# A change to a kernel

A Trainium2 kernel in Tile. Each change is traced through the code before it is run; then its result is given, and at the end why.

## The inputs

From the reference program:

~~~python
D_MODEL = 1024
BATCH = 1
SEQ = 1024
DEPTH = 1
N_META = 16
Q_BLOCK = 128
N_DIFF_HEADS = 4
DIFF_QK_DIM = 64
DIFF_V_DIM = 2 * DIFF_QK_DIM
DIFF_WIDTH = N_DIFF_HEADS * DIFF_V_DIM
N_SB_HEADS = 8
SB_HEAD_DIM = 64
SB_WIDTH = N_SB_HEADS * SB_HEAD_DIM
MIX_WIDTH = DIFF_WIDTH + SB_WIDTH
PROJ_SIZES = (
    N_DIFF_HEADS * 2 * DIFF_QK_DIM,
    N_DIFF_HEADS * 2 * DIFF_QK_DIM,
    N_DIFF_HEADS * DIFF_V_DIM,
    N_SB_HEADS * SB_HEAD_DIM,
    N_SB_HEADS * SB_HEAD_DIM,
    N_SB_HEADS * SB_HEAD_DIM,
)
PROJ_WIDTH = sum(PROJ_SIZES)
D_FF = 2816
CONV_WIDTH = 3
EPS = 1e-6
kernel_name = "hymba_diffattn_stickbreaking_convffn"
_drawn_inputs = setup_inputs
def setup_inputs(seed: int = 0) -> dict:
    key = jax.random.key(seed)
    ks = jax.random.split(key, 16)
    f32 = jnp.float32
    nrm = lambda k, shape, s: jax.random.normal(k, shape, f32) * s
    return {
        "x": nrm(ks[0], (BATCH, SEQ, D_MODEL), 1.0),
        "meta_tokens": nrm(ks[1], (N_META, D_MODEL), 1.0),
        "g_attn": 1.0 + nrm(ks[2], (DEPTH, D_MODEL), 0.02),
        "w_in": nrm(ks[3], (DEPTH, D_MODEL, PROJ_WIDTH), D_MODEL ** -0.5),
        "lam_q1": nrm(ks[4], (DEPTH, DIFF_QK_DIM), 0.1),
        "lam_k1": nrm(ks[5], (DEPTH, DIFF_QK_DIM), 0.1),
        "lam_q2": nrm(ks[6], (DEPTH, DIFF_QK_DIM), 0.1),
        "lam_k2": nrm(ks[7], (DEPTH, DIFF_QK_DIM), 0.1),
        "g_diff": 1.0 + nrm(ks[8], (DEPTH, DIFF_V_DIM), 0.02),
        "g_sb": 1.0 + nrm(ks[9], (DEPTH, SB_HEAD_DIM), 0.02),
        "w_out": nrm(ks[10], (DEPTH, MIX_WIDTH, D_MODEL), MIX_WIDTH ** -0.5),
        "g_ffn": 1.0 + nrm(ks[11], (DEPTH, D_MODEL), 0.02),
        "w_up": nrm(ks[12], (DEPTH, D_MODEL, 2 * D_FF), D_MODEL ** -0.5),
        "conv_w": nrm(ks[13], (DEPTH, CONV_WIDTH, 2 * D_FF), CONV_WIDTH ** -0.5),
        "conv_b": nrm(ks[14], (DEPTH, 2 * D_FF), 0.01),
        "w_down": nrm(ks[15], (DEPTH, D_FF, D_MODEL), D_FF ** -0.5),
        "g_final": 1.0 + nrm(jax.random.fold_in(key, 99), (D_MODEL,), 0.02),
    }
def setup_inputs(seed=0):
    import zlib
    import numpy as np
    out = dict(_drawn_inputs(seed))
    spreads = {}
    factors = {'lam_k1': 3.76,
     'lam_q2': 3.955,
     'g_diff': 5.873,
     'g_sb': 4.522,
     'g_ffn': 4.637,
     'conv_b': 8.0,
     'g_final': 2.858}
    for name, (base, spread) in spreads.items():
        noise = np.random.default_rng([zlib.crc32(name.encode()), seed]).standard_normal(out[name].shape)
        drawn = base * np.exp(spread * noise) if base else spread * noise
        out[name] = __import__('jax').numpy.asarray(drawn.astype(out[name].dtype))
    for name, factor in factors.items():
        out[name] = (out[name] * factor).astype(out[name].dtype)
    return out
~~~

## The kernel

This version passes the check below. Parts that the changes do not touch are left out, as marked.

~~~python
from contextlib import ExitStack
import concourse.bass as bass
import concourse.tile as tile
from concourse import mybir
from concourse._compat import with_exitstack
from concourse.masks import make_identity
F32 = mybir.dt.float32
F32R = mybir.dt.float32r
BF16 = mybir.dt.bfloat16
I32 = mybir.dt.int32
AF = mybir.ActivationFunctionType
ALU = mybir.AluOpType
PSUM = bass.MemoryType.PSUM
DRAM = bass.MemoryType.DRAM
P = 128
D = 1024
SEQ = 1024
META = 16
L = SEQ + META
KT = D // P
NT = SEQ // P
TOK0 = META - 2
NQ = L - TOK0
DFF = 2816
NF = DFF // P
N_DIFF = 4
UNITS = 2 * N_DIFF
LAM_INIT = 0.8 - 0.6
EPS = 1e-6
NEG = -1.0e32
MAGIC = 1597463007.0
HALF = SEQ // 2
SUB = HALF // 2
PLAIN = 3
N_ROWS = 4
N_PAIRS = (NF - N_ROWS) // 2
G_PAIRS = 3
ENTRIES = 12
STAGED = 8
EARLY = 7
B_EARLY = 0
TL = True
A_BUFS = 7
ORDER = ((3, 0), (2, 0), (3, 1), (2, 1), (1, 0), (0, 0), (1, 1), (0, 1))
LATE_TILES = (5, 6, 7, 8)
EARLY_TILES = (3, 4, 0, 1, 2)
OUT_A, OUT_B, OUT_C = range(0, 3), range(3, 6), range(6, 8)
COL = 0.4219
UNIT_D = 21014.0
UNIT_S = 28514.0
PROJ_NS = 32500.0
OUT_NS = 28000.0
AHEAD = 0.05
WINDOW = 6000.0
S_AHEAD = 2
N_LATE = 12
AHEAD_OUT = 2
LOAD_NS = 4000.0
BEHIND = 2
def f(ap):
    return ap.bitcast(F32)
def tok_span(t):
    return (0, META) if t == 0 else (META + P * (t - 1), P)
def q_span(t):
    return (0, 2) if t == 0 else (2 + P * (t - 1), P)
def even_chunks(n, most):
    k = -(-n // most)
    out, at = [], 0
    for i in range(k):
        w = -(-(n - at) // (k - i))
        w += w % 2
        w = min(w, n - at)
        out.append((at, w))
        at += w
    return out
@with_exitstack
def hybrid_block(ctx: ExitStack, tc: tile.TileContext, x, meta, g_attn, w_in, lq1, lk1, lq2, lk2,
                 g_diff, g_sb, w_out, g_ffn, w_up, conv_w, conv_b, w_down, g_final, out):
    nc = tc.nc
    const = ctx.enter_context(tc.tile_pool(name="const", bufs=1))
    banks = ctx.enter_context(ExitStack())
    psum = banks.enter_context(tc.tile_pool(name="psum", bufs=2, space=PSUM))
    dram = ctx.enter_context(tc.tile_pool(name="dram", bufs=1, space=DRAM))
    def bank(tag):
        return psum.tile([P, 512], F32, tag=tag, name=f"ps_{tag}", bufs=2)
    nc.scalar.preload_act_table_set("natural_log_exp_and_others")
    ident = const.tile([P, P], F32, name="ident")
    make_identity(nc, ident)
    eps = const.tile([P, 1], F32, name="eps")
    nc.vector.memset(eps, EPS)
    one_d = const.tile([P, 1], F32, name="one_d")
    nc.vector.memset(one_d, 1.0 / 128.0)
    one_s = const.tile([P, 2], F32, name="one_s")
# ... lines 94 to 96 left out
    gd = const.tile([P, 1], F32, name="gd")
    gs = const.tile([P, 1], F32, name="gs")
    lam2 = const.tile([P, 2], F32, name="lam2")
    lam = const.tile([P, 1], F32, name="lam")
    cw = const.tile([P, 2 * NF, 3], F32, name="cw")
    cb = const.tile([P, 2 * NF], F32, name="cb")
    def small_inputs():
        lams = pr.tile([P, 6, 64], F32, tag="s", name="lams", bufs=3)
        lam4, lamp = lams[:, 0:4], lams[:, 4:6]
        for i, v in enumerate((lq1, lk1, lq2, lk2)):
            nc.sync.dma_start(lam4[:, i, :], v.broadcast_to([P, 64]))
        nc.sync.dma_start(gd, g_diff)
        nc.sync.dma_start(gs[0:64], g_sb)
        nc.sync.dma_start(gs[64:128], g_sb)
        nc.sync.dma_start(cw, conv_w)
        nc.sync.dma_start(cb, conv_b)
        nc.vector.tensor_scalar(gd, gd, 1.0 - LAM_INIT, None, op0=ALU.mult)
        nc.vector.tensor_tensor(lamp, lam4[:, 0::2, :], lam4[:, 1::2, :], op=ALU.mult)
        nc.vector.tensor_reduce(lam2, lamp, axis=mybir.AxisListType.X, op=ALU.add)
        nc.scalar.activation(lam2, lam2, AF.Exp)
        nc.vector.tensor_tensor(lam, lam2[:, 0:1], lam2[:, 1:2], op=ALU.subtract)
        nc.vector.tensor_scalar(lam, lam, -1.0, -LAM_INIT, op0=ALU.mult, op1=ALU.add)
    def rstd(pool, ss, n, tag):
        w = pool.tile([P, 4], F32, tag=tag, name=tag, bufs=4)
        l, y, m, u = (w[:n, i : i + 1] for i in range(4))
        nc.scalar.activation(l, ss, AF.Ln, bias=eps[:n], scale=1.0 / D)
        nc.scalar.activation(y, l, AF.Exp, scale=-0.5)
        nc.vector.tensor_scalar(m, ss, 1.0 / D, EPS, op0=ALU.mult, op1=ALU.add)
        nc.vector.tensor_scalar(u, m, y, y, op0=ALU.mult, op1=ALU.mult)
        nc.vector.tensor_scalar(u, u, -0.5, 1.5, op0=ALU.mult, op1=ALU.add)
        nc.vector.tensor_scalar(m, u, y, None, op0=ALU.mult)
        return m
    def rsqrt_cols(pool, src, scale, n, cols, tag, eps=None):
        w = pool.tile([P, 3, cols], F32, tag=tag, name=tag, bufs=3)
        m, y, u = (w[:n, i, :] for i in range(3))
        if eps is None:
            nc.vector.tensor_scalar(m, src, scale, EPS, op0=ALU.mult, op1=ALU.add)
        else:
            nc.vector.tensor_tensor(m, src, eps, op=ALU.add)
        nc.vector.tensor_scalar(y.bitcast(I32), m.bitcast(I32), 1, None, op0=ALU.logical_shift_right)
        nc.vector.tensor_scalar(y.bitcast(I32), y.bitcast(I32), -1.0, MAGIC, op0=ALU.mult, op1=ALU.add)
        for _ in range(3):
# ... lines 139 to 142 left out
    def transpose_half(src, n, places, tag):
        ps = bank(tag)
        v = ps.rearrange("p (a b) -> p a b", b=P)
        for j in range(4):
            nc.tensor.transpose(v[:, j, :n], src[:n, j * P : (j + 1) * P], ident[:n, :n])
        for hi, lo, c0, r0 in places:
            w = n - r0
            nc.scalar.copy(hi[:, :, c0 : c0 + w], v[:, :, r0:n])
            nc.vector.tensor_tensor(lo[:, :, c0 : c0 + w], v[:, :, r0:n], f(hi)[:, :, c0 : c0 + w], op=ALU.subtract)
    def transpose_split(src, n, places, tags):
        for half in range(2):
            ks = slice(half * 4, half * 4 + 4)
            transpose_half(src[:, 512 * half : 512 * half + 512], n,
                           [(hi[:, ks], lo[:, ks], c0, r0) for hi, lo, c0, r0 in places], tags[half])
    merged = dram.tile([UNITS, P, 2, NQ], F32, name="merged")
    y_rows = dram.tile([NT + 1, P, D], F32, name="y_rows")
    gated = dram.tile([N_ROWS, P, SEQ], F32, name="gated")
    blocks = dram.tile([N_PAIRS, 7, P, HALF], F32, name="blocks")
    down_sums = dram.tile([N_PAIRS, 2, P, D], F32, name="down_sums")
    left, left_out, right, right_a, right_b = (ExitStack() for _ in range(5))
    pw = ctx.enter_context(tc.tile_pool(name="pw", bufs=1, side="left"))
    pl = left.enter_context(tc.tile_pool(name="pl", bufs=1, side="left"))
    pn = ctx.enter_context(tc.tile_pool(name="pn", bufs=1, side="right"))
    pr = right.enter_context(tc.tile_pool(name="pr", bufs=1, side="right"))
    pk_odd = right_a.enter_context(tc.tile_pool(name="pk_odd", bufs=1, side="right"))
    pk_even = right_b.enter_context(tc.tile_pool(name="pk_even", bufs=1, side="right"))
    xT_hi = pl.tile([P, KT, L], F32R, name="xT_hi")
    xT_lo = pl.tile([P, KT, L], F32R, name="xT_lo")
    gains = []
    rows = {}
    def spread_gains():
        row = pr.tile([1, D], F32, tag="aT", name="g_attn_row", bufs=3)
        nc.sync.dma_start(row, g_attn)
        one = pr.tile([1, P], F32, tag="vT", name="one_row", bufs=2)
        nc.vector.memset(one, 1.0)
        for h in range(2):
            ps = bank("tr")
            nc.tensor.matmul(ps, one, row[:, 512 * h : 512 * h + 512], start=True, stop=True)
            gains.append(ps)
    def load_rows(ts_):
        for t in ts_:
            tag, bufs = ("a", A_BUFS) if t < A_BUFS else ("s", 3)
            rows[t] = pr.tile([P, D], F32, tag=tag, name="xt", bufs=bufs)
            nc.sync.dma_start(rows[t][: tok_span(t)[1]], meta if t == 0 else x[P * (t - 1) : P * t, :])
    def first_norm(t):
        t0, n = tok_span(t)
        xt = rows[t]
        ss = pr.tile([P, 1], F32, tag="ss", name="ss", bufs=4)
        junk = pn.tile([P, D], BF16, tag="yb", name="junk")
        nc.scalar.activation(junk[:n], xt[:n], AF.Square, accum_out=ss[:n])
        r = rstd(pr, ss[:n], n, "rs")
        for h, tag in enumerate(("s", "av")):
            hs, ks = slice(512 * h, 512 * h + 512), slice(4 * h, 4 * h + 4)
            nc.vector.scalar_tensor_tensor(xt[:n, hs], xt[:n, hs], r, gains[h][:n], op0=ALU.mult, op1=ALU.mult)
            transpose_half(xt[:, hs], n, [(xT_hi[:, ks], xT_lo[:, ks], t0, 0)], tag)
    table = pr.tile([P, L], F32, name="table")
    def fill_table():
        iota = pr.tile([P, L], I32, tag="s", name="iota", bufs=3)
        nc.gpsimd.iota(iota, pattern=[[1, L]], base=-(L - P), channel_multiplier=-1)
        nc.vector.tensor_copy(table, iota)
        nc.gpsimd.affine_select(table, table, pattern=[[-1, L]], compare_op=ALU.is_ge, fill=NEG, base=L - P, channel_multiplier=1)
    def w_in_tiles():
        for u in range(UNITS):
            i0 = u if u < N_DIFF else 3 * N_DIFF + (u - N_DIFF)
            for i in (i0 + N_DIFF, i0, i0 + 2 * N_DIFF):
                yield w_in[i]
        for u in range(AHEAD_OUT):
            yield w_out[P * u : P * (u + 1), :]
    raw_turn = [0]
    def raw_tile():
        t = pw.tile([P, D], F32, tag=f"raw{raw_turn[0] % 2}", name="raw")
        if 2 * N_PAIRS in sums_at or not sums_at:
            raw_turn[0] += 1
        return t
    sums_at = []
    def down_blocks(src, p, h):
        return [src(p, r).rearrange("p (c x) -> p c x", c=2)[:, :, SUB * h : SUB * h + SUB] for r in range(2)]
    def down_sums_piece():
        if not sums_at:
            sums_at.append(0)
            sums_at.append(None)
        step, b = sums_at
        if step == 2 * N_PAIRS:
            return
        p, h = divmod(step, 2)
        if b is None:
            b = pw.tile([P, 4, SUB], F32, tag=f"raw{1 - raw_turn[0] % 2}", name="down_b")
            for r, s in enumerate(down_blocks(lambda p, r: w_down[P * (N_ROWS + 2 * p + r) : P * (N_ROWS + 2 * p + r + 1), :], p, h)):
                nc.sync.dma_start(b[:, 2 * r : 2 * r + 2], s)
            sums_at[1] = b
            return
        b11, b12, b21, b22 = (b[:, i] for i in range(4))
        nc.gpsimd.tensor_tensor(b11, b12, b11, op=ALU.subtract)
        nc.gpsimd.tensor_tensor(b12, b22, b12, op=ALU.subtract)
        nc.gpsimd.tensor_tensor(b22, b22, b11, op=ALU.subtract)
        nc.gpsimd.tensor_tensor(b21, b21, b22, op=ALU.subtract)
        for r, d in enumerate(down_blocks(lambda p, r: down_sums[p, r], p, h)):
            nc.sync.dma_start(d, b[:, 2 * r : 2 * r + 2])
        sums_at[:] = step + 1, None
    def load_w(src):
        raw = raw_tile()
        nc.sync.dma_start(raw, src)
        if len(w_taken) == 2:
            both = pk_odd.tile([P, 2, D], F32R, tag="k", name="w_v0")
            hi, lo = both[:, 0], both[:, 1]
        else:
            hi = pw.tile([P, D], F32R, tag="wh", name="wh", bufs=2)
            lo = pw.tile([P, D], F32R, tag="wl", name="wl", bufs=2)
        w_taken.append(1)
        nc.scalar.copy(hi, raw)
        nc.gpsimd.tensor_tensor(lo, raw, f(hi), op=ALU.subtract)
        return hi, lo
    w_src, w_ready, w_taken = w_in_tiles(), [], []
    def load_next_w():
        for src in w_src:
            w_ready.append(load_w(src))
            break
    def take_w():
        while len(w_ready) < 2 and len(w_taken) < 3 * UNITS + AHEAD_OUT:
            load_next_w()
        return w_ready.pop(0)
    def proj_pieces(ps, hi, lo, c0, w):
        for kt in range(KT):
            for i, (a, b) in enumerate(((hi, xT_hi), (hi, xT_lo), (lo, xT_hi))):
                nc.tensor.matmul(ps[:, :w], a[:, kt * P : (kt + 1) * P], b[:, kt, c0 : c0 + w],
                                 start=(kt == 0 and i == 0), stop=(kt == KT - 1 and i == 2))
            yield 3 * w * COL
    def evac_stack(ps, dst, c0, w, scale):
        cs = slice(c0, c0 + w)
        for r, s in ((slice(0, 64), 0), (slice(64, 128), 1)):
            nc.scalar.activation(dst[r, s, cs], ps[r, :w], AF.Copy, scale=scale)
        for r, s, q in ((slice(0, 64), 0, slice(64, 128)), (slice(64, 128), 1, slice(0, 64))):
            nc.vector.scalar_tensor_tensor(dst[q, s, cs], ps[r, :w], scale, f(dst)[r, s, cs], op0=ALU.mult, op1=ALU.subtract)
    def project_kq(what, hi_lo, dst, u, c0, w):
        ps = bank("mm")
        yield from proj_pieces(ps, *hi_lo, c0 + (0 if what == "k" else TOK0), w)
        if u:
            down_sums_piece()
        evac_stack(ps, dst, c0, w, 2.0 ** (2 * u - 1) if what == "k" and u < N_DIFF else 1.0)
    def project_v(hi_lo, g, u):
        c0 = tok_span(g[0])[0]
        w = tok_span(g[-1])[0] + tok_span(g[-1])[1] - c0
        vT = pr.tile([P, 400], F32, tag="vT", name="vT", bufs=2)
        ps = bank("mm")
        yield from proj_pieces(ps, *hi_lo, c0, w)
        if u:
            down_sums_piece()
        nc.scalar.copy(vT[:, :w], ps[:, :w])
        return g, c0, vT
    def put_meta_values(src, v, diff):
        if diff:
            v0 = v[:, 0, 0, :]
            nc.gpsimd.memset(f(v0)[:80], 0.0)
            nc.scalar.copy(v0[:META], src[:, 0])
            nc.vector.tensor_tensor(v0[64 : 64 + META], src[:, 0], f(v0)[:META], op=ALU.subtract)
        else:
            v0 = v[:, 0]
            nc.gpsimd.memset(f(v0)[:48], 0.0)
            s4 = v0[:META].rearrange("p h (e d) -> p h e d", d=64)
            nc.scalar.copy(s4[:, :, 0, :], src[:, 0])
            nc.vector.tensor_tensor(s4[:, :, 1, :], src[:, 0], f(s4)[:, :, 0, :], op=ALU.subtract)
        nc.gpsimd.tensor_copy(v0[32 : 32 + META], f(v0)[:META])
    def put_values(g, c0, vT, v, diff):
        for ts_ in (g,) if g[0] else ((0,), g[1:]):
            ps = bank("tr")
            pv = ps.rearrange("p (a b) -> p a b", b=P)
            n = tok_span(ts_[0])[1]
            for j, tt in enumerate(ts_):
                t0 = tok_span(tt)[0] - c0
                nc.tensor.transpose(pv[:n, j, :], vT[:, t0 : t0 + n], ident)
            m = len(ts_)
            kk = slice(ts_[0], ts_[0] + m)
            src = pv[:n, :m, :]
            if diff:
                d_hi, d_lo = v[:n, kk, 0, :], v[:n, kk, 1, :]
            else:
                s4 = v[:n, kk].rearrange("p k h (e d) -> p k h e d", d=64)
                d_hi, d_lo = s4[:, :, :, 0, :], s4[:, :, :, 1, :]
                src = src.rearrange("p k (h d) -> p k h d", d=64)
            if ts_ == (0,):
                put_meta_values(src, v, diff)
                continue
            nc.scalar.copy(d_hi, src)
            nc.vector.tensor_tensor(d_lo, src, f(d_hi), op=ALU.subtract)
    units = {}
    done = {"scored": 0, "weighed": 0, "jobs": 0}
    def first_unit():
        kz = pk_even.tile([P, 2, L], F32R, tag="k", name="kz")
        qz = pk_even.tile([P, 2, NQ], F32R, tag="q", name="qz")
        v = pk_even.tile([P, NT + 1, 2, P], F32R, tag="v", name="v")
        load_rows((0, 1))
        spread_gains()
        load_rows((2,))
        load_next_w()
        load_rows((3,))
        load_next_w()
        load_rows((4, 5, 6))
        copied = None
        for i, g in enumerate(((0, 1, 2), (3, 4, 5), (6, 7, 8))):
            for t in g:
                first_norm(t)
            if i == 0:
                wk, wq = w_ready
                w_ready.clear()
                load_next_w()
                load_rows((7, 8))
            k0 = tok_span(g[0])[0]
            w = tok_span(g[-1])[0] + P - k0
            yield from project_kq("k", wk, kz, 0, k0, w)
            q0 = max(0, k0 - TOK0)
            yield from project_kq("q", wq, qz, 0, q0, w - (k0 + TOK0 if i == 0 else 0))
            if i == 2:
                units[0] = {"k": kz, "q": qz}
            if i == 0:
                wv = w_ready.pop()
                small_inputs()
                fill_table()
            fresh = yield from project_v(wv, g, 0)
            if copied:
                put_values(*copied, v, True)
                yield 300.0
            copied = fresh
        put_values(*copied, v, True)
        units[0]["v"] = v
        yield 300.0
    def project(u):
        diff = u < N_DIFF
        pk = pk_odd if u % 2 else pk_even
        yield lambda: u < 2 or done["scored"] >= u - 1
        kz = pk.tile([P, 2, L], F32R, tag="k", name="kz")
        qz = pk.tile([P, 2, NQ], F32R, tag="q", name="qz")
        wk = take_w()
        wq = take_w()
        for c0, w in even_chunks(L, 512):
            yield from project_kq("k", wk, kz, u, c0, w)
        wv = take_w()
        for c0, w in even_chunks(NQ, 512):
            yield from project_kq("q", wq, qz, u, c0, w)
        units[u] = {"k": kz, "q": qz}
        yield lambda: u < 2 or done["weighed"] >= u - 1
        v = pk.tile([P, NT + 1, 2, P], F32R, tag="v", name="v")
        copied = None
        for g in ((0, 1, 2, 3), (4, 5, 6), (7, 8)):
            fresh = yield from project_v(wv, g, u)
            if copied:
                put_values(*copied, v, diff)
                yield 327.0
            copied = fresh
        put_values(*copied, v, diff)
        units[u]["v"] = v
        yield 218.0
    pe_last = [None]
    def score_bank(t, m, i, z):
        qz, qs, kz, cq = z
        c, n = q_span(t)
        c0, w = even_chunks(META + P * t, 512)[i]
        wide = 256 if t == 1 else w
        ps = bank("s")
        nc.tensor.matmul(ps[:n, :wide], qz[:, m, c : c + n], kz[:, m, c0 : c0 + wide], start=True, stop=False)
        pe_last[0] = nc.tensor.matmul(ps[:n, :wide], qs[:, m, c - cq : c - cq + n], kz[:, m, c0 : c0 + wide], start=False, stop=True)
        return ps, c0, w, 2 * wide * COL
    def a_tile():
        return pr.tile([P, L], F32, tag="a", name="a", bufs=A_BUFS)
    def s_tile():
        return pr.tile([P, L + 1], F32, tag="s", name="s", bufs=3)
    sums = {}
    def diff_tile(t, u, z, found):
        n = q_span(t)[1]
        keys = META + P * t
        tab0 = L - keys if t else L - P - TOK0
        es = [a_tile(), s_tile()]
        s0 = sums[u][:n, t : t + 1]
        st = pr.tile([P, 8], F32, tag="st", name="st", bufs=4)
        s1, ratio = st[:n, 6:7], st[:n, 7:8]
        for m in range(2):
            s = es[m]
            least = 3.0e38
            for i in range(len(even_chunks(keys, 512))):
                ps, c0, w, cost = score_bank(t, m, i, z)
                at = st[:n, 3 * m + i : 3 * m + i + 1]
                nc.vector.tensor_tensor_reduce(
                    s[:n, c0 : c0 + w], ps[:n, :w], table[:n, tab0 + c0 : tab0 + c0 + w],
                    scale=-(2.0 ** (-2 * (u + 1))), scalar=least, op0=ALU.add, op1=ALU.min, accum_out=at)
                least = at
# ... lines 427 to 432 left out
    def stick_tile(t, m, z, found):
# ... lines 434 to 445 left out
        for dst, fill in ((s, 1.0), (b, 0.0)):
            nc.gpsimd.affine_select(dst[:n, d0 : d0 + dn], dst[:n, d0 : d0 + dn], pattern=[[-1, dn]], compare_op=ALU.is_gt,
                                    fill=fill, base=off, channel_multiplier=1)
        nc.gpsimd.memset(s[:n, keys : keys + 1], 1.0)
        rev = slice(keys - 1, None, -1)
        nc.vector.tensor_tensor_scan(s[:n, rev], s[:n, rev], s[:n, rev], 1.0, op0=ALU.mult, op1=ALU.bypass)
        (nc.gpsimd if t else nc.vector).tensor_tensor(b[:n, :keys], b[:n, :keys], s[:n, 1 : keys + 1], op=ALU.mult)
        found.append((t, b))
    jobs = []
    for u in range(UNITS):
        todo = [(c, m) for c, m in ORDER if m == 0 or u >= N_DIFF]
        for c, m in todo:
            ts_ = [2 * c + 1, 2 * c + 2] if c else [0, 1, 2]
            jobs.append({"u": u, "c": c, "m": m, "ts": ts_, "cq": q_span(ts_[0])[0], "w": sum(q_span(t)[1] for t in ts_),
                         "tiles": [], "scored": False, "last": (c, m) == todo[-1]})
    def score_strand():
        swapped = {}
        for job in jobs:
            u, cq, w = job["u"], job["cq"], job["w"]
            kz, qz = units[u]["k"], units[u]["q"]
            if u < N_DIFF and u not in sums:
                sums[u] = pr.tile([P, NT + 1], F32, tag="sums", name="sums", bufs=2)
                nc.gpsimd.memset(sums[u], 1.0)
            if (u, cq) not in swapped:
                qs = pr.tile([P, 2, 258], F32R, tag="qs", name="qs", bufs=3)
                nc.sync.dma_start(f(qs)[0:64, :, :w], f(qz)[64:128, :, cq : cq + w])
                nc.sync.dma_start(f(qs)[64:128, :, :w], f(qz)[0:64, :, cq : cq + w])
                swapped[u, cq] = qs
            z = (qz, swapped[u, cq], kz, cq)
            for t in job["ts"]:
                if u < N_DIFF:
                    yield from diff_tile(t, u, z, job["tiles"])
                else:
                    yield from stick_tile(t, job["m"], z, job["tiles"])
            job["scored"] = True
            if job["last"]:
                done["scored"] = u + 1
            yield 0.0
    pending = []
    def rounds_of(job):
        last = job["tiles"][-1][0]
        if job["tiles"][0][0] == 0:
            return [(0,), (1,), (2,)]
        return [(k, k + 1) for k in range(1, last - 1, 2)] + [(last, last - 1), (0,)]
    def turn(job, ks):
        tiles, cq, w, diff = job["tiles"], job["cq"], job["w"], job["u"] < N_DIFF
        ps = bank("tr")
        aT = pr.tile([P, 2, 512], F32R, tag="aT", name="aT", bufs=3)
        first = []
        for j, kt in enumerate(ks):
            kk0, kn = tok_span(kt)
            for t, a in tiles:
                if kt <= t:
                    qq, qn = q_span(t)
                    at = j * w + qq - cq
                    first.append(at)
                    pe_last[0] = nc.tensor.transpose(ps[:kn, at : at + qn], a[:qn, kk0 : kk0 + kn], ident[:qn, :qn])
        f0, end = min(first), w * len(ks)
        if ks == (0,):
            nc.gpsimd.memset(f(aT)[: job["meta"], 0, :w], 0.0)
            nc.scalar.copy(aT[:META, 0, :w], ps[:META, :w])
            nc.vector.tensor_tensor(aT[32 : 32 + META, 0, :w], ps[:META, :w], f(aT)[:META, 0, :w], op=ALU.subtract)
            if diff:
                nc.gpsimd.tensor_copy(aT[64 : 64 + META, 0, :w], f(aT)[:META, 0, :w])
        else:
            if f0:
                nc.gpsimd.memset(f(aT)[:kn, :, :f0], 0.0)
            nc.scalar.copy(aT[:kn, 0, f0:end], ps[:kn, f0:end])
            nc.vector.tensor_tensor(aT[:kn, 1, f0:end], ps[:kn, f0:end], f(aT)[:kn, 0, f0:end], op=ALU.subtract)
        pending.append((job, ks, aT))
        return 109.0 * len(first)
    def multiply():
        job, ks, aT = pending.pop(0)
        w, head, diff = job["w"], job["m"], job["u"] < N_DIFF
        if "av" not in job:
            job["av"] = bank("av")
        av, v = job["av"], units[job["u"]]["v"]
        cost = 0.0
        for part in range(2):
            for j, kt in enumerate(ks):
                kn = tok_span(kt)[1] if kt else job["meta"]
                for vi, ai in job["todo"] if kt else ((0 if diff else head, 0),):
                    if ai == part:
                        pe_last[0] = nc.tensor.matmul(av[:, :w], v[:kn, kt, vi, :], aT[:kn, ai, j * w : (j + 1) * w],
                                                      start=job["count"] == 0, stop=job["count"] == job["products"] - 1)
                        job["count"] += 1
                        cost += w * COL
        if job["count"] == job["products"]:
            weighed(job)
        return cost
    norms = []
    outs = {}
    def weighed(job):
        u, c, m, w, av = job["u"], job["c"], job["m"], job["w"], job["av"]
        if m == 0:
            o = pn.tile([P, 342], F32, tag="o", name="o", bufs=4)[:, :w]
            outs[c] = (job["cq"], w, o, job["ts"])
        o = outs[c][2]
        if u < N_DIFF:
            nc.scalar.copy(o, av[:, :w])
        else:
            tmp = pn.tile([64, 258], F32, tag="sq", name="tmp", bufs=2)
            nc.scalar.copy(tmp[:, :w], av[64:128, :w])
            nc.vector.tensor_tensor(o[64 * m : 64 * m + 64], av[0:64, :w], tmp[:, :w], op=ALU.add)
        if (u < N_DIFF or m == 1) and c % 2 == 0:
            norms.append((u, [outs.pop(c + 1), outs.pop(c)]))
        if job["last"]:
            done["weighed"] = u + 1
        done["jobs"] += 1
    def weigh_strand():
        for job in jobs:
            while pending and not job["scored"]:
                yield multiply()
            diff, head = job["u"] < N_DIFF, job["m"]
            job["todo"] = ((0, 0), (1, 0), (0, 1)) if diff else ((head, 0), (head, 1))
            job["meta"] = 64 + META if diff else 32 + META
            job["products"] = job["tiles"][-1][0] * len(job["todo"]) + 1
            job["count"] = 0
# ... lines 564 to 570 left out
    def norm_strand():
        for _ in range(2 * UNITS):
            u, chunks = norms.pop(0)
            diff = u < N_DIFF
            heads = 1 if diff else 2
            g = gd if diff else gs
            t0 = min(min(ts_) for *_, ts_ in chunks)
            cols = {t: slice(heads * (t - t0), heads * (t - t0 + 1)) for *_, ts_ in chunks for t in ts_}
            ms = bank("av")
            for cq, w, o, ts_ in chunks:
                sq = pn.tile([P, 258], F32, tag="sq", name="sq", bufs=2)
                nc.scalar.activation(sq[:, :w], o, AF.Square)
                for t in ts_:
                    at = q_span(t)[0] - cq
                    nc.tensor.matmul(ms[:, cols[t]], sq[:, at : at + P], one_d if diff else one_s, start=True, stop=True)
            n = heads * len(cols)
            if diff:
                s0 = sums[u][:, t0 : t0 + n]
                ep = pn.tile([P, 5], F32, tag="ep", name="ep", bufs=2)[:, :n]
                nc.vector.scalar_tensor_tensor(ep, s0, EPS, s0, op0=ALU.mult, op1=ALU.mult)
                y = rsqrt_cols(pn, ms[:, :n], None, P, n, "hn", ep)
            else:
                y = rsqrt_cols(pn, ms[:, :n], 1.0, P, n, "hn")
            yb = pn.tile([P, 10, 64], F32, tag="yb", name="yb")
# ... lines 595 to 598 left out
            for cq, w, o, ts_ in chunks:
# ... lines 600 to 605 left out
                mc = pn.tile([P, 2, 258], F32R, tag="mc", name="mc", bufs=2)
                nc.scalar.copy(mc[:, 0, :w], o)
                nc.gpsimd.tensor_tensor(mc[:, 1, :w], o, f(mc)[:, 0, :w], op=ALU.subtract)
                nc.sync.dma_start(merged[u, :, :, cq : cq + w], f(mc)[:, :, :w])
                for t in ts_:
# ... lines 611 to 613 left out
    def load_raw(src):
        raw = raw_tile()
        nc.sync.dma_start(raw, src)
        return raw
    def load_split(src, tag, raw=None):
        raw = load_raw(src) if raw is None else raw
        bufs = {"wu": (3, 3), "wd": (2, 1)}.get(tag, (2, 2))
        hi = room[tag].tile([P, D], F32R, tag=tag + "h", name=tag + "h", bufs=bufs[0])
        lo = room[tag].tile([P, D], F32R, tag=tag + "l", name=tag + "l", bufs=bufs[1])
        nc.scalar.copy(hi, raw)
        nc.gpsimd.tensor_tensor(lo, raw, f(hi), op=ALU.subtract)
        return hi, lo
    def load_out(us, tag):
        return [load_split(w_out[P * u : P * (u + 1), :], tag) for u in us]
    def resid(t):
        return room["accm"][:2] if t == 0 else room["acc"][:, t - 1, :]
    def load_merged(t, us):
        c, n = q_span(t)
        mt = room["wd"].tile([P, 3, 2, P], F32R, tag="mt", name="mt", bufs=3)
        if t == 0:
            nc.gpsimd.memset(f(mt)[:, : len(us), 0, :34], 0.0)
        for s in range(2):
            dst = f(mt)[:, : len(us), s, :n] if t else f(mt)[:, : len(us), 0, 32 * s : 32 * s + n]
            nc.sync.dma_start(dst, merged[us[0] : us[-1] + 1, :, s, c : c + n].rearrange("u p c -> p u c"))
        if us[0] == 0:
            nc.sync.dma_start(resid(t), x[P * (t - 1) : P * t, :] if t else meta[TOK0:META, :])
        return mt
    def out_meta(us, wo, mt):
        for h in range(2):
# ... lines 643 to 649 left out
            if us is OUT_C:
                low = pn.tile([P, 2, 258], F32, tag="mc", name="low", bufs=2).rearrange("p a b -> p (a b)")[:2, :512]
                nc.scalar.copy(low, room["accm"][32:34, hs])
                nc.vector.tensor_tensor(resid(0)[:, hs], resid(0)[:, hs], low, op=ALU.add)
        if us is OUT_C:
            square_sum(0)
    def square_sum(t):
        n = q_span(t)[1]
        junk = pn.tile([P, D], BF16, tag="yb", name="junk")
        nc.scalar.activation(junk[:n], resid(t), AF.Square, accum_out=room["ss"][:n, t : t + 1])
    def out_tile(t, us, wo, mt):
        n = q_span(t)[1]
        for h in range(2):
# ... lines 663 to 669 left out
            nc.vector.tensor_tensor(resid(t)[:, hs], resid(t)[:, hs], ps[:n], op=ALU.add)
        if us is OUT_C:
            square_sum(t)
    visits = [(us, t) for us, ts_ in ((OUT_A, LATE_TILES + EARLY_TILES), (OUT_B, LATE_TILES), (OUT_C, LATE_TILES),
                                      (OUT_B, EARLY_TILES), (OUT_C, EARLY_TILES)) for t in ts_]
    fetched = []
    def there(k):
        us, t = visits[k]
        return all((u, t) in merged_at for u in us)
    def fetch_until(k):
        while len(fetched) <= min(k, len(visits) - 1) and there(len(fetched)):
            us, t = visits[len(fetched)]
            fetched.append(load_merged(t, us))
    visit = [0]
    def out_part(us, wo, ts_):
        for t in ts_:
            k = visit[0]
            visit[0] += 1
            assert visits[k] == (us, t)
            if k >= len(fetched):
                yield lambda: there(k)
                fetch_until(k)
                yield LOAD_NS
            fetch_until(k + 2)
            yield from out_tile(t, us, wo, fetched[k]) if t else out_meta(us, wo, fetched[k])
    def out_strand():
        while len(w_ready) < AHEAD_OUT:
            load_next_w()
        raw = load_raw(w_out[P * AHEAD_OUT : P * (AHEAD_OUT + 1), :])
        left.close()
        pacc = ctx.enter_context(tc.tile_pool(name="pacc", bufs=1, side="left", reuse_waits="tile"))
        room["acc"] = pacc.tile([P, NT, D], F32, name="acc")
        room["w"] = pw
        room["wd"] = left_out.enter_context(tc.tile_pool(name="pwd", bufs=1, side="left", reuse_waits="tile"))
        room["ss"] = pn.tile([P, NT + 1], F32, name="ss")
        nc.gpsimd.memset(room["ss"], 1.0)
        wa = w_ready + [load_split(None, "wd", raw)]
        room["accm"] = room["wd"].tile([34, D], F32, tag="wdh", name="accm", bufs=2)
        nc.gpsimd.memset(room["accm"], 0.0)
        yield from out_part(OUT_A, wa, LATE_TILES)
        yield lambda: done["weighed"] >= UNITS - 1
        right_b.close()
        room["wu"] = left_out.enter_context(tc.tile_pool(name="pwu", bufs=1, side="left", reuse_waits="tile"))
        wb = load_out(OUT_B, "wu")
        yield from out_part(OUT_A, wa, EARLY_TILES)
        wc = load_out(OUT_C, "w")
        yield from out_part(OUT_B, wb, LATE_TILES + EARLY_TILES[:B_EARLY])
        yield from out_part(OUT_C, wc, LATE_TILES)
        room["late"] = True
        yield from out_part(OUT_B, wb, EARLY_TILES[B_EARLY:])
        yield from out_part(OUT_C, wc, EARLY_TILES[:2])
        room["middle"] = True
        yield from out_part(OUT_C, wc, EARLY_TILES[2:])
    def fill_strand():
        yield from first_unit()
        for u in range(1, UNITS):
            yield from project(u)
        yield from out_strand()
    S, W, N, F = score_strand(), weigh_strand(), norm_strand(), fill_strand()
    marks = []
    at = {"att": 0.0, "fill": 0.0, "gate": lambda: True, "mark": None}
    def fill_one():
        if not at["gate"]():
            return False
        got = next(F, None)
        at["gate"] = got if callable(got) else (lambda: got is not None)
        if not callable(got) and got is not None:
            at["fill"] += got
        return got is not None
    def attend(cost):
        at["att"] += cost or 0.0
        if cost:
            marks.append((at["att"], pe_last[0]))
# ... lines 743 to 747 left out
        while at["fill"] < share:
            if at["mark"] is None:
                ok = fill_one()
            else:
                with tc.issue_after(at["mark"].ins):
                    ok = fill_one()
            if not ok:
                break
    late = 0
    for i, job in enumerate(jobs):
        while job["u"] not in units or "q" not in units[job["u"]]:
            assert fill_one()
        for ahead in jobs[i : i + 1 + S_AHEAD]:
# ... lines 761 to 767 left out
        while done["jobs"] == i:
            attend(next(W))
            k += 1
            if late and (k >= N_LATE or done["jobs"] > i):
                late = 0
                attend(next(N))
# ... lines 774 to 779 left out
    while "late" not in room:
        assert fill_one()
    right_a.close()
    right.close()
    right_f, right_g, left_s = ExitStack(), ExitStack(), ExitStack()
    pd = ctx.enter_context(tc.tile_pool(name="pd", bufs=1, side="right", reuse_waits="tile"))
    pf = right_f.enter_context(tc.tile_pool(name="pf", bufs=1, side="right", reuse_waits="tile"))
    yh, yl = zip(*[[pf.tile([P, KT, HALF + 2], F32R, name=f"y{p}{h}") for p in "hl"] for h in range(2)])
    pg = right_g.enter_context(tc.tile_pool(name="pg", bufs=1, side="right", reuse_waits="tile"))
    gb = pg.tile([P, D], F32, tag="gb", name="g_ffn_b")
    nc.sync.dma_start(gb, g_ffn.broadcast_to([P, D]))
    def second_norm(ts_):
        t0, n = min(ts_), len(ts_)
        r = rsqrt_cols(pn, room["ss"][:, t0 : t0 + n], 1.0 / D, P, n, "hn")
        for t in ts_:
            c, m = q_span(t)
            yn = pg.tile([P, D], F32, tag="yn", name="yn", bufs=2)
# ... lines 797 to 803 left out
    def split_w(pool, tags, src, bufs):
        hi = pool.tile([P, D], F32R, tag=tags[0], name=tags[0], bufs=bufs)
        lo = pool.tile([P, D], F32R, tag=tags[1], name=tags[1], bufs=bufs)
        w = src.shape[-1]
        nc.scalar.copy(hi[:, :w], src)
        nc.gpsimd.tensor_tensor(lo[:, :w], src, f(hi)[:, :w], op=ALU.subtract)
        return hi, lo
    def conv(c, src, fc):
        n = c.shape[-1]
        taps = [src[:, j : j + n] if len(src.shape) == 2 else src[:, :, j : j + n] for j in range(3)]
        nc.scalar.activation(c, taps[2], AF.Identity, bias=cb[:, fc : fc + 1], scale=cw[:, fc, 2:3])
        for j in (1, 0):
            nc.vector.scalar_tensor_tensor(c, taps[j], cw[:, fc, j : j + 1], c, op0=ALU.mult, op1=ALU.add)
    def plain_chunk(ff, wts, h, s):
        cs = []
        for fc, (hi, lo), tag, ctag, bufs in ((ff, wts[0], "s", "o", 4), (NF + ff, wts[1], "av", "mc", 2)):
# ... lines 820 to 826 left out
            c = pn.tile([P, 342], F32, tag=ctag, name="c", bufs=bufs)[:, :SUB]
# ... lines 828 to 832 left out
        at = HALF * h + SUB * s
# ... lines 834 to 840 left out
    def plain_weights(ff, last):
        ws = []
        for i in range(2):
            raw = load_raw(w_up[NF * i + ff])
            pool, tags, bufs = (pw, ("wh", "wl"), 2) if last and i else (pd, ("dh", "dl"), 3)
            ws.append(split_w(pool, tags, raw, bufs))
        return ff, ws
# ... lines 848 to 851 left out
    for args in plain:
        plain_chunk(*args, 1, 0)
    right_g.close()
    left_out.close()
    ps_ = left_s.enter_context(tc.tile_pool(name="ps", bufs=1, side="left", reuse_waits="tile"))
    s1, s2, s4 = ([ps_.tile([P, KT // 2, HALF + 2], F32R, name=f"s{i}{p}") for p in "hl"] for i in (1, 2, 4))
# ... lines 858 to 861 left out
    HD = D // 2
    def block_sums(t):
        n, c = (P, q_span(t)[0]) if t else (2, 0)
        r0 = load_rows_of_y(y_rows[t, :n, :], n, "ta")
        r1 = load_rows_of_y(y_rows[t + NT // 2, P - n :, :], n, "tb")
        sa = pw.tile([P, D], F32, tag="wh", name="sa", bufs=2)[:n]
        sb = pw.tile([P, D], F32, tag="wl", name="sb", bufs=2)[:n]
        lo, hi = slice(0, HD), slice(HD, D)
        nc.vector.tensor_tensor(sa[:, lo], r1[:, lo], r1[:, hi], op=ALU.add)
        nc.vector.tensor_tensor(sa[:, hi], sa[:, lo], r0[:, lo], op=ALU.subtract)
        nc.vector.tensor_tensor(sb[:, hi], r0[:, hi], sa[:, hi], op=ALU.subtract)
        for (dst, src) in ((s1, sa[:, lo]), (s2, sa[:, hi]), (s4, sb[:, hi])):
            transpose_half(src, n, [(dst[0], dst[1], c, 0)], "tr")
    def block_difference(t):
        n, c = (P, q_span(t)[0]) if t else (2, 0)
        r = pw.tile([P, D], F32, tag="wl", name="rd", bufs=2)[:n]
        nc.sync.dma_start(r[:, :HD], y_rows[t, :n, :HD])
        nc.sync.dma_start(r[:, HD:], y_rows[t + NT // 2, P - n :, :HD])
        nc.vector.tensor_tensor(r[:, :HD], r[:, :HD], r[:, HD:], op=ALU.subtract)
        transpose_half(r[:, :HD], n, [(s3[0], s3[1], c, 0)], "tr")
    def load_rows_of_y(src, n, tag):
        rows = ps_.tile([P, D], F32, tag=tag, name="rows")[:n]
        nc.sync.dma_start(rows, src)
        return rows
    def sums(*ts_):
        for t in ts_:
            block_sums(t)
    def differences(*ts_):
        for t in ts_:
            block_difference(t)
# ... lines 892 to 909 left out
    differences(0)
    banks.close()
    psx = banks.enter_context(tc.tile_pool(name="psx", bufs=1, space=PSUM, reuse_waits="tile"))
    def pair():
        return psx.tile([P, 2, 512], F32, tag="x", name="x", bufs=4)[:, :, : SUB + 2]
    raws = {}
    def load_up(ff):
        g, u = load_raw(w_up[ff]), load_raw(w_up[NF + ff])
        ta = ps_.tile([P, D], F32, tag="ta", name="ta")
        tb = ps_.tile([P, D], F32, tag="tb", name="tb")
        lo, hi = slice(0, HD), slice(HD, D)
        nc.gpsimd.tensor_tensor(ta[:, lo], u[:, lo], g[:, lo], op=ALU.subtract)
        nc.gpsimd.tensor_tensor(tb[:, hi], u[:, hi], u[:, lo], op=ALU.subtract)
        nc.gpsimd.tensor_tensor(tb[:, lo], u[:, hi], ta[:, lo], op=ALU.subtract)
        nc.gpsimd.tensor_tensor(ta[:, hi], g[:, hi], tb[:, lo], op=ALU.subtract)
        raws[ff] = (g, tb, ta, u[:, hi])
    entries = [(ff, i) for ff in range(PLAIN, NF) for i in range(4)]
    ready = {}
    def prepare(k):
        if k < len(entries):
            ff, i = entries[k]
            if i == 0:
                load_up(ff)
            ready[k] = split_w(pd, ("dh", "dl"), raws[ff][i], 3)
    def product(x, w, at, y, start, stop):
        for kt in range(KT // 2):
            ks = slice(at + kt * P, at + (kt + 1) * P)
            for i, (a, b) in enumerate(((0, 0), (0, 1), (1, 0))):
                for s in range(2):
                    nc.tensor.matmul(x[:, s], w[a][:, ks], y[b][:, kt, SUB * s : SUB * s + SUB + 2],
                                     start=start and kt == 0 and i == 0, stop=kt == KT // 2 - 1 and i == 2,
                                     skip_group_check=not (start and stop))
    def kept(x, pool, tag, bufs):
        t = pool.tile([P, 2, SUB + 2], F32, tag=tag, name="kept", bufs=bufs)
        return t, nc.scalar.copy(t, x)
    def gate(ff, cg, cu, h):
        silu = nc.scalar.activation(cg[:, h], cg[:, h], AF.Silu)
        nc.vector.tensor_tensor(cg[:, h], cg[:, h], cu[:, h], op=ALU.mult)
        if ff < N_ROWS:
            nc.sync.dma_start(gated[ff, :, HALF * h : HALF * h + HALF], flat(cg[:, h]))
        elif ((ff - N_ROWS) % 2, h) in BLOCKS:
            put_block(ff, BLOCKS[(ff - N_ROWS) % 2, h], cg[:, h])
        return silu
    BLOCKS = {(0, 0): 0, (1, 0): 1, (1, 1): 5}
    def flat(v):
        return v.rearrange("p s c -> p (s c)")
    def put_block(ff, i, src):
        nc.sync.dma_start(blocks[(ff - N_ROWS) // 2, i], flat(src))
    def gated_sums(ff, before, cg, cu):
        (a11, a21), (a12, a22) = ([flat(t[:, h]) for h in range(2)] for t in (before, cg))
        s3, s1 = (flat(cu[:, h]) for h in range(2))
        nc.vector.tensor_tensor(s3, a11, a21, op=ALU.subtract)
        put_block(ff, 3, cu[:, 0])
        nc.vector.tensor_tensor(s1, a21, a22, op=ALU.add)
        put_block(ff, 4, cu[:, 1])
        nc.vector.tensor_tensor(a11, s1, a11, op=ALU.subtract)
        put_block(ff, 2, before[:, 0])
        nc.vector.tensor_tensor(a12, a12, a11, op=ALU.subtract)
        put_block(ff, 6, cg[:, 0])
    prepare(0)
    prepare(1)
    rest = sums_of = before = None
    for ff in range(PLAIN, NF):
        k = 4 * (ff - PLAIN)
        pool, tag, bufs = (pw, "wh", 2) if ff % 3 else (ps_, "cg", 1)
        cg = pool.tile([P, 2, 2, SUB], F32, tag=tag, name="cg", bufs=bufs)
        cu = pw.tile([P, 2, 2, SUB], F32, tag="wl", name="cu", bufs=2)
# ... lines 977 to 981 left out
        if rest:
            with tc.issue_after(copied.ins):
                rest()
        product(y, w, HD, a12, True, True)
# ... lines 986 to 990 left out
        u2, copied = kept(x, pn, "mc", 2)
        with tc.issue_after(copied.ins):
            conv(cg[:, 0], y, ff)
        product(z, w, HD, s3, True, False)
# ... lines 995 to 1004 left out
        if sums_of:
            gated_sums(*sums_of)
            sums_of = None
        prepare(k + 5)
        w = ready.pop(k + 3)
# ... lines 1010 to 1012 left out
        def rest(ff=ff, cg=cg, cu=cu, v=v):
            last = gate(ff, cg, cu, 1)
            conv(cu[:, 0], v, NF + ff)
            return last, gate(ff, cg, cu, 0)
        if ff >= N_ROWS and (ff - N_ROWS) % 2:
            sums_of = ff, before, cg, cu
        before = cg
    right_f.close()
    ph = ctx.enter_context(tc.tile_pool(name="ph", bufs=1, side="right", reuse_waits="tile"))
    lower, upper = slice(0, HD), slice(HD, D)
    groups = [range(p, min(p + G_PAIRS, N_PAIRS)) for p in range(0, N_PAIRS, G_PAIRS)]
    steps = [(i, p) for group in groups for i in range(7) for p in group]
    steps += [(i, N_PAIRS + r) for r in range(N_ROWS) for i in range(2)]
    taken, pi = {}, []
    def take(k):
# ... lines 1028 to 1030 left out
        raw = ph.tile([P, D], F32, tag="raw", name="down_raw", bufs=STAGED)
        if q < N_PAIRS:
            ff = N_ROWS + 2 * q
            b11, b12, b21, b22 = (w_down[P * r : P * (r + 1), cs] for r in (ff, ff + 1) for cs in (lower, upper))
# ... lines 1035 to 1037 left out
        else:
            ff = q - N_PAIRS
            nc.sync.dma_start(raw, w_down[P * ff : P * (ff + 1), :] if i else gated[ff])
        at = k % ENTRIES
        pool, tags, bufs = (pd, ("dh", "dl"), 3) if at < 3 else (ph, ("eh", "el"), EARLY - 3) if at < EARLY else (pi[0], ("ih", "il"), ENTRIES - EARLY)
        hi, lo = (pool.tile([P, D], F32R, tag=tag, name=tag, bufs=bufs) for tag in tags)
        taken[k] = hi, lo
        nc.scalar.copy(hi, raw)
        for engine, cs in ((nc.gpsimd, lower), (nc.vector, upper)):
            engine.tensor_tensor(lo[:, cs], raw[:, cs], f(hi)[:, cs], op=ALU.subtract)
    def bank_of(tag):
        return psd.tile([P, 512], F32, tag=tag, name=f"ps_{tag}", bufs=4)
    def add(t, cs, ps):
        h = resid(t)
        nc.vector.tensor_tensor(h[:, cs], h[:, cs], ps, op=ALU.add)
    half_nt = NT // 2
    CHAINS = (("x", True, 0, lower), ("y", True, 0, lower), ("x", False, half_nt, lower), ("y", True, half_nt, upper),
# ... lines 1055 to 1058 left out
    gated_sums(*sums_of)
    banks.close()
    left_s.close()
    pi.append(ctx.enter_context(tc.tile_pool(name="pi", bufs=1, side="left", reuse_waits="tile")))
    for k in range(EARLY, ENTRIES):
        take(k)
    psd = banks.enter_context(tc.tile_pool(name="psd", bufs=1, space=PSUM, reuse_waits="tile"))
    with tc.issue_after(silus[0].ins), tc.issue_after(silus[1].ins):
        nc.scalar.preload_act_table_set("natural_log_exp_and_others")
    k = 0
# ... lines 1069 to 1087 left out
    gb = pw.tile([P, D], F32, tag="wh", name="g_final_b", bufs=2)
    nc.sync.dma_start(gb, g_final.broadcast_to([P, D]))
    rows = [(*taken[k + 2 * r], *taken[k + 2 * r + 1]) for r in range(N_ROWS)]
    for t in range(1, NT + 1):
# ... lines 1092 to 1099 left out
        ss = pn.tile([P, 1], F32, tag="ssf", name="ssf", bufs=4)
        junk = pn.tile([P, D], BF16, tag="yb", name="junk")
# ... lines 1102 to 1106 left out
def kernel(**inputs):
    import numpy as _np
    import concourse.bacc as _bacc
    import concourse.tile as _tile
    from concourse import mybir as _mybir
    from concourse.bass_utils import run_bass_kernel_spmd as _run
    a = {k: _np.asarray(v) for k, v in inputs.items()}
    laid = {
# ... lines 1115 to 1134 left out
    for name, v in laid.items():
        v = _np.ascontiguousarray(v)
        arrays[f"in_{name}"] = v
        args.append(nc.dram_tensor(f"in_{name}", v.shape, _mybir.dt.from_np(v.dtype), kind="ExternalInput").ap())
    args.append(nc.dram_tensor("out_0", (SEQ, D), _mybir.dt.float32, kind="ExternalOutput").ap())
    with _tile.TileContext(nc, schedule_with_timeline_sim=TL) as tc:
        hybrid_block(tc, *args)
    r = _run(nc, [arrays], core_ids=[0])
    return r.results[0]["out_0"].reshape(1, SEQ, D)
~~~

## The check

Each version is built for the chip and then run in the instruction-level simulator with its race detector on. The run must end, and the outputs must be finite and agree with the reference within bounds. A version can fail by a data race, a semaphore race, a deadlock, NaN or inf, wrong values, a read of memory that it has not written, or a refusal by the build. The simulator fills memory that was never written with NaN and refuses most reads of bytes that still belong to an earlier tile. Tile gives a tile its slot at its first write; tiles of one tag take their slots in the order in which the code first writes them, while other ready work may be reordered; a deadlock over slots is found when the kernel is built.

## Change 1, to the kernel above

~~~diff
--- before.py
+++ after.py
@@ -276,17 +276,13 @@
     def project_kq(what, hi_lo, dst, u, c0, w):
         ps = bank("mm")
         yield from proj_pieces(ps, *hi_lo, c0 + (0 if what == "k" else TOK0), w)
-        if u:
-            down_sums_piece()
         evac_stack(ps, dst, c0, w, 2.0 ** (2 * u - 1) if what == "k" and u < N_DIFF else 1.0)
-    def project_v(hi_lo, g, u):
+    def project_v(hi_lo, g):
         c0 = tok_span(g[0])[0]
         w = tok_span(g[-1])[0] + tok_span(g[-1])[1] - c0
         vT = pr.tile([P, 400], F32, tag="vT", name="vT", bufs=2)
         ps = bank("mm")
         yield from proj_pieces(ps, *hi_lo, c0, w)
-        if u:
-            down_sums_piece()
         nc.scalar.copy(vT[:, :w], ps[:, :w])
         return g, c0, vT
     def put_meta_values(src, v, diff):
@@ -357,7 +353,7 @@
                 wv = w_ready.pop()
                 small_inputs()
                 fill_table()
-            fresh = yield from project_v(wv, g, 0)
+            fresh = yield from project_v(wv, g)
             if copied:
                 put_values(*copied, v, True)
                 yield 300.0
@@ -383,7 +379,7 @@
         v = pk.tile([P, NT + 1, 2, P], F32R, tag="v", name="v")
         copied = None
         for g in ((0, 1, 2, 3), (4, 5, 6), (7, 8)):
-            fresh = yield from project_v(wv, g, u)
+            fresh = yield from project_v(wv, g)
             if copied:
                 put_values(*copied, v, diff)
                 yield 327.0
@@ -509,7 +505,10 @@
                 nc.gpsimd.tensor_copy(aT[64 : 64 + META, 0, :w], f(aT)[:META, 0, :w])
         else:
             if f0:
-                nc.gpsimd.memset(f(aT)[:kn, :, :f0], 0.0)
+                cleared = nc.gpsimd.memset(f(aT)[:kn, :, :f0], 0.0)
+                if diff:
+                    with tc.issue_after(cleared.ins):
+                        down_sums_piece()
             nc.scalar.copy(aT[:kn, 0, f0:end], ps[:kn, f0:end])
             nc.vector.tensor_tensor(aT[:kn, 1, f0:end], ps[:kn, f0:end], f(aT)[:kn, 0, f0:end], op=ALU.subtract)
         pending.append((job, ks, aT))
~~~

### Trace

**Step 1. The hunks.**
- `project_kq` loses `if u: down_sums_piece()`. That call touches pool `pw`, tags `raw0`/`raw1`, and the DRAM tile `down_sums`.
- `project_v` loses the same call and its parameter `u`.
- Two call sites, in `first_unit` and `project`, drop that argument.
- `turn` names the clearing memset `cleared`. When `diff` is true it calls `down_sums_piece()` under `tc.issue_after(cleared.ins)`. That adds GpSimd subtracts and sync-queue DMAs on the same tags.

**Step 2. Signatures.** Is any caller left with three arguments? The printed callers are `project_v(wv, g)` in `first_unit` and in `project`, and the body no longer reads `u`. In `turn`, `diff` is bound on its first line. `.ins` is the attribute also taken from `pe_last[0]` and `copied`, and the memset result is an instruction of the same sort. This closes.

**Step 3. How many calls does the work need?** `NF = 2816 // 128 = 22`, so `N_PAIRS = (22 - 4) // 2 = 9` and `2 * N_PAIRS = 18` steps. Each step takes two calls. With `b is None` the call allocates `down_b`, issues two loads, stores `b` and returns. The next call does four subtracts and two stores, then `sums_at[:] = step + 1, None`. The total is 36 calls.

Before the change, each unit 1 to 7 gave `even_chunks(1040, 512)` = 3 chunks for k, `even_chunks(1026, 512)` = 3 for q, and 3 groups for v. That is 9 per unit and 63 in all, so the 36th fell in unit 4 and later calls returned at once.

**Step 4. How many calls does the new place make?** The call needs `f0` nonzero, `ks != (0,)` and `diff`.

Diff jobs keep only `m == 0` from `ORDER`, so each of units 0 to 3 has c = 3, 2, 1, 0.

First trip, c = 3: `ts = [7, 8]`, `cq = 2 + 128 * 6 = 770`, `w = 256`. `rounds_of` gives (1,2), (3,4), (5,6), (8,7), (0,).
- In (1,2) tile 7 satisfies `kt <= t`, so `at = 0 + 770 - 770 = 0` and `f0 = 0`: no call. (3,4) and (5,6) behave alike.
- In (8,7), j = 0 has kt = 8, so only tile 8 qualifies and `at = 898 - 770 = 128`; j = 1 gives 256 and 384. `f0 = 128`: one call.
- (0,) takes the other branch.

Middle trips, c = 2 and c = 1: the last pair again gives `f0 = 128`, one call each.

Last trip, c = 0: `ts = [0, 1, 2]`, `cq = 0`, rounds (0,), (1,), (2,). Round (1,) gives `f0 = 2` and round (2,) gives `f0 = 130`: two calls.

A unit therefore makes 3 + 2 = 5 calls, and four diff units make 20.

Part of `weigh_strand` is left out, so could it run a round more than once? `job["products"]` for c = 3 is 8 * 3 + 1 = 25: the three full pairs give 18, the pair (8,7) gives 6, and meta gives 1. One `turn` per round matches `stop=job["count"] == job["products"] - 1`. So 20 stands.

**Step 5. State after call 20.** Twenty calls complete ten steps and leave `sums_at = [10, None]`. No printed line after the diff units calls `down_sums_piece`: the only printed call is the one in `turn`, guarded by `if diff`, and units 4 to 7 make it false. Steps 10 to 17 are never done.

**Step 6. First consequence: DRAM.** Steps 10 to 17 are p = 5 to 8, both halves, so `down_sums[5:9]` stays unwritten. The lines of `take` that would read it are partly left out, so who reads it is not followed further here. If it is read, the simulator meets NaN-filled memory. That happens only in a run, so a fault in the build would come earlier.

**Step 7. Second consequence: the raw slots.** `raw_tile` allocates from `pw`, which has `bufs=1`, under `tag=f"raw{raw_turn[0] % 2}"`. The turn advances only `if 2 * N_PAIRS in sums_at or not sums_at`. With `[10, None]`, 18 is not in the list and the list is not empty, so `raw_turn` stays frozen for the rest of the kernel. Every later `raw_tile()` uses one tag with one slot. In the passing code `sums_at` reached `[18, None]` and alternation resumed.

Does any later code hold two raws at once?
- `load_w` loads one raw, and `nc.scalar.copy` and the GpSimd subtract consume it. The next load only waits for those two: this serialises and does not cycle.
- `out_strand` takes one raw early, and `load_split(None, "wd", raw)` consumes it before `load_out` asks for another.
- `plain_weights` splits each raw before the next `load_raw`. Harmless.
- `load_up` is different: `g, u = load_raw(w_up[ff]), load_raw(w_up[NF + ff])`.

**Step 8. `load_up` by hand, ff = 3.** Take the frozen tag as rawX. `g`'s DMA is the first write of a rawX tile and takes the only slot. `u`'s DMA is the first write of the next rawX tile, and it needs `g` released. `g` is released after all its accessors, among them `nc.gpsimd.tensor_tensor(ta[:, lo], u[:, lo], g[:, lo], op=ALU.subtract)`. That instruction reads `u`, so it needs `u`'s DMA done. The DMA waits for the release, the release waits for the subtract, and the subtract waits for the DMA. This is a cycle.

Could `u` be written first under another order? Tiles of one tag are first written in code order, `g` then `u`, and both are rawX either way. Nor does a `g`-only reader break it: the first reader of `g` already needs `u`, and `ta[:, hi]` and `split_w` on `raws[ff][0]` come later still. The cycle is certain whatever the parity of X.

**Step 9. The other new accesses.** While steps run, `down_b` uses `raw{1 - turn % 2}`, the tag opposite to the frozen weight slot, so it does not collide with `load_w`. The issue edge from `cleared` reaches only the GpSimd subtracts traced in the block, since the DMAs sit on the sync queue, and those subtracts come after the memset in code order: no cycle. GpSimd operands are SBUF tiles, as the Trainium skill requires, since GpSimd cannot touch PSUM. `b` carries over between calls of different jobs; its loads and reads are tracked accesses of one tile. These close.

**Step 10. Weighing.** The move cuts 36 needed calls to 20. Two faults follow: unwritten `down_sums` blocks, which could show only in the simulator, and the frozen `raw_turn`, which makes `g` and `u` in `load_up` contend for a single slot. The second is a slot cycle met when the kernel is scheduled at build, on every order, so it comes first. The forecast is a deadlock found by the build.

Verdict before the run: it deadlocks (chance of passing: 3 in 100).

### Result

The version deadlocked.

~~~text
DeadlockException: Deadlock detected!
Tile raw_9757 (needed by I-9758, InstDMACopy from kernel.py::615) is waiting for a slot of tag 'raw1' of pool 'pw' (bufs=1); all of that tag's slots are held by raw_9755.
If the tiles on a line above must be live at the same time, raise bufs= for their tag or give some of them another tag.
  line 1139, in kernel: with _tile.TileContext(nc, schedule_with_timeline_sim=TL) as tc:
~~~

## Trying a fix

Steps 4, 5, 7 and 8 found this fault. The holder `raw_9755` is `g` and `raw_9757` is `u` of `load_up`, both under `raw1` with `bufs=1`, because 20 calls leave `sums_at` at `[10, None]`. The repair must supply all 36 calls; dropping the guard `if diff` does so at one piece per site.

~~~diff
--- before.py
+++ after.py
@@ -507,7 +507,6 @@
             if f0:
                 cleared = nc.gpsimd.memset(f(aT)[:kn, :, :f0], 0.0)
-                if diff:
-                    with tc.issue_after(cleared.ins):
-                        down_sums_piece()
+                with tc.issue_after(cleared.ins):
+                    down_sums_piece()
             nc.scalar.copy(aT[:kn, 0, f0:end], ps[:kn, f0:end])
             nc.vector.tensor_tensor(aT[:kn, 1, f0:end], ps[:kn, f0:end], f(aT)[:kn, 0, f0:end], op=ALU.subtract)
~~~

Units 4 to 7 each run both values of `m`, so each adds 10 calls to the 20 of the diff units. The 36th falls in unit 5, job (0, 0), before `load_up`; `raw_turn` then alternates again and every `down_sums` block is written. Until then only one weight raw is live at a time, and `down_b` has the other tag. No space is added. The remaining risk is a scheduling or semaphore fault from the later GpSimd subtracts and DMAs. Chance of passing: 86 in 100.

The patched version passed the check.

The run confirms the repair: nothing deadlocks and the whole check passes; it was not run on a chip. The patch cures the fault: all 18 steps finish by unit 5, and `raw_turn` moves again. It gives up the limit to diff units. The message does not name `load_up`, but line 615 is the DMA of `load_raw`, and the numbers 9755, 9757 and 9758 fit two `load_raw` calls with nothing between them, which among the printed callers only `load_up` makes.

## Why change 1 failed

The deciding rule is the code's: each raw tag of `pw` has `bufs=1`, and `raw_tile` alternates the two tags again only when `2 * N_PAIRS in sums_at`. `load_up` needs two raws live at once, so, once the side task has begun, it depends on that task having ended. The original kernel had the same `load_up`, protected by 63 available calls, of which 36 were needed.

On a chip. The build stops while the instructions are being ordered, so no program exists and nothing reaches a chip.

The trace in hindsight. The forecast was right. Step 7 decided it by finding `raw_turn` frozen, resting on the 20 calls of step 4; step 8 closed the cycle. Step 4 met the left-out part of `weigh_strand` and closed the doubt through `products` = 25; the result fits. The second fault, unwritten `down_sums` for pairs 5 to 8, was not run, since the build stopped first, and its reader in `take` is partly left out; the patched version has calls enough for all 18 steps and does not have it.

To carry over. When a stepwise side task moves to another call site, count the calls the new site makes against the steps needed, and check what other code keys on the task's finished state, here the alternation of the raw tags.
